# A change to a kernel

A Trainium2 kernel in raw Bass. Each change is traced through the code before it is run; then its result is given, and at the end why.

## The inputs

From the reference program:

~~~python
D_MODEL = 1024
BATCH = 1
SEQ = 512
DEPTH = 1
CHUNK = 64
D_MIX = D_MODEL
D_LRU = D_MIX // 2
LRU_BLOCKS = 8
LRU_BLOCK = D_LRU // LRU_BLOCKS
CONV_WIDTH = 4
LRU_C = 8.0
GLA_HEADS = 4
GLA_DV = (D_MIX - D_LRU) // GLA_HEADS
GLA_DK = GLA_DV // 2
GLA_K = GLA_HEADS * GLA_DK
GLA_V = GLA_HEADS * GLA_DV
GATE_RANK = 16
GATE_TAU = 16.0
D_FF = ((8 * D_MODEL // 3 + 255) // 256) * 256
EPS = 1e-6
SPLIT_SIZES = (D_LRU, D_LRU, GLA_K, GLA_K, GLA_V, GLA_V, GATE_RANK)
P_IN = sum(SPLIT_SIZES)
SPLIT_IDX = tuple(int(v) for v in np.cumsum(SPLIT_SIZES)[:-1])
DEPTH_2 = 2
N_A_LAYERS = DEPTH_2 // 2
N_B_LAYERS = DEPTH_2 - N_A_LAYERS
RMS_EPS = 1e-6
RET_HEADS = 4
RET_QK_DIM = D_MODEL // RET_HEADS
RET_V_DIM = 2 * D_MODEL // RET_HEADS
RET_CHUNK = 128
RET_IN = 2 * RET_HEADS * RET_QK_DIM + 2 * RET_HEADS * RET_V_DIM
FFN_HIDDEN = ((8 * D_MODEL + 3 * 256 - 1) // (3 * 256)) * 256
NSA_HEADS = 16
NSA_GROUPS = 4
NSA_REP = NSA_HEADS // NSA_GROUPS
NSA_HEAD_DIM = 64
def setup_inputs(seed=0):
    out = dict(first_inputs(seed))
    for name, value in second_inputs(seed + 1).items():
        if name != "x":
            out[name + "_2"] = value
    return out
def setup_inputs(seed=0):
    import zlib
    import numpy as np
    out = dict(_drawn_inputs(seed))
    spreads = {}
    factors = {'lru_ba': 8.0, 'lru_bi': 8.0}
    for name, (base, spread) in spreads.items():
        noise = np.random.default_rng([zlib.crc32(name.encode()), seed]).standard_normal(out[name].shape)
        drawn = base * np.exp(spread * noise) if base else spread * noise
        out[name] = __import__('jax').numpy.asarray(drawn.astype(out[name].dtype))
    for name, factor in factors.items():
        out[name] = (out[name] * factor).astype(out[name].dtype)
    return out
~~~

## The kernel

This version passes the check below. Parts that the changes do not touch are left out, as marked.

~~~python
from contextlib import ExitStack
import math
import concourse.bass as bass
import numpy as np
from concourse import mybir
F32 = mybir.dt.float32
F32R = mybir.dt.float32r
ACT = mybir.ActivationFunctionType
ALU = mybir.AluOpType
AX_X = mybir.AxisListType.X
S = 512
EPS = 1e-6
NEG = -1.0e30
GUARD = -1.0e20
TINY = 1.1754943508222875e-38
RAW_SLOTS = 3
W_SLOTS = 3
LOOK = 2
GEMM_BANKS = 4
VEC_NAMES = [
    ("norm1", 8), ("norm2", 8), ("final_norm", 8), ("mix_pre0", 8), ("mix_post0", 8), ("ffn_pre0", 8),
    ("ffn_post0", 8), ("kv_norm", 8), ("mix_pre1", 8), ("mix_post1", 8), ("ffn_pre1", 8), ("ffn_post1", 8),
    ("conv_w", 16), ("conv_b", 4), ("lru_ba", 4), ("lru_bi", 4), ("lru_lambda", 4), ("b_alpha", 2),
    ("gla_norm", 1), ("pe_k", 16), ("pe_v", 16),
]
VEC_AT = {}
_n = 0
for _name, _w in VEC_NAMES:
# ... lines 29 to 34 stand in the diff
    def __init__(self):
        self.units, self.first, self.bank, self._turn = [], {}, {}, 0
    def turn(self):
        b = self._turn
        self._turn = (b + 1) % GEMM_BANKS
        return b
    def tile(self, name, m, bank=None):
        kt = K_TILES[name]
        self.first[name, m] = len(self.units)
        self.bank[name, m] = self.turn() if bank is None else bank
        for k in range(0, kt, 8):
            self.units.append((name, m, k * 128, min(8, kt - k) * 128))
    def tokens(self, name, c):
        self.first[name, c] = len(self.units)
        for tt in range(4):
            self.bank[name, c, tt] = self.turn()
        for q in range(4):
            self.units.append((name, c, q * 1024, 1024))
    def end(self, name, m):
        return self.first[name, m] + (K_TILES[name] - 1) // 8
OPEN_IN = (0, 1, 16, 10)
def plan():
    p = Plan()
    for m in OPEN_IN + (11, 8, 9, 2, 3):
        p.tile("w_in_t", m)
    p.tokens("w_in_v", 0)
    for m in (12, 13, 14, 15, 4, 5, 6, 7):
        p.tile("w_in_t", m)
# ... lines 63 to 70 left out
    for h in range(4):
        for m in range(4):
            p.tile("ret_t", 8 * h + m)
        p.tokens("ret_v", h)
        for j in range(4):
            p.bank["scores", h, j] = p.turn()
        for m in range(4, 8):
            p.tile("ret_t", 8 * h + m)
# ... lines 79 to 86 left out
    for m in range(2, 8):
        p.tile("nsa_t", m, bank=7)
    for m in range(8):
        p.tile("nsa_out", m)
# ... lines 91 to 97 left out
    def did(self, *keys):
        self.count += 1
        for key in keys:
            self.value[key] = self.count
        return self.sem
# ... lines 103 to 107 left out
def build(nc, D, out):
    p = plan()
    n_units = len(p.units)
    with ExitStack() as ctx:
        def sem(name):
            return ctx.enter_context(nc.semaphore(name))
        def sb(name, shape, dt=F32, stack=ctx):
            return stack.enter_context(nc.sbuf_tensor(name, shape, dt))
        XT = sb("XT", [128, 8, S])
        AH = sb("AH", [128, 8, S], F32R)
        AL = sb("AL", [128, 8, S], F32R)
        RAW = [sb(f"RAW{i}", [128, 1024]) for i in range(RAW_SLOTS)]
        WH = [sb(f"WH{i}", [128, 1024], F32R) for i in range(W_SLOTS)]
        WL = [sb(f"WL{i}", [128, 1024], F32R) for i in range(W_SLOTS)]
# ... lines 122 to 133 left out
        BANK = [ctx.enter_context(nc.psum_tensor(f"bank{i}", [128, 512], F32)) for i in range(8)]
        with ExitStack() as ar:
# ... lines 136 to 138 left out
            LB = [[sb(f"LB{i}_{j}", [128, S], stack=ar) for j in range(5)] for i in range(2)]
# ... lines 140 to 173 left out
        with ExitStack() as ar:
# ... lines 175 to 193 left out
            SM = sb("SM", [128, 4, 4], stack=ar)
# ... lines 195 to 213 left out
        w_high, x_high, squared, rooted = (signal(n) for n in ("w_high", "x_high", "squared", "rooted"))
        free_a, lru_a, gla_a, gate_a, hid_a, ret_a, kv_a, exped, turned = (
            signal(n) for n in ("free_a", "lru_a", "gla_a", "gate_a", "hid_a", "ret_a", "kv_a", "exped", "turned"))
        w_low, x_low, added, inverse, stream = (signal(n) for n in ("w_low", "x_low", "added", "inverse", "stream"))
        free_v, lru_v, gla_v, gate_v, hid_v, ret_v, kv_v, scaled, mixed, set_v = (
            signal(n) for n in ("free_v", "lru_v", "gla_v", "gate_v", "hid_v", "ret_v", "kv_v", "scaled", "mixed",
                                "set_v"))
        zeroed = signal("zeroed")
        def freed(key):
            by = [s for s in (free_a, free_v, scaled, stream, mixed, gla_v, x_low) if key in s.value]
            return (by or [free_v])[0].at(key)
        def landed(u):
            return s_raw[u % RAW_SLOTS], 16 * (u // RAW_SLOTS + 1)
        def V(name, i=0, n=1):
            at = VEC_AT[name] + i
            return vec[:, at:at + n]
        lam = V("lru_lambda", 0, 4)
        ab, ee, sden, ss, s2, pol, mx = (small[:, 4 * i:4 * i + 4] for i in range(7))
        cneg, cpos = small[:, 28:32], small[:, 32:36]
        eps = small[:, 63:64]
        gain2, once, twice, both = small[:, 36:44], small[:, 44:48], small[:, 48:52], small[:, 52:56]
        ZT, msk = T[0], T[3]
        SUM2, SQ2 = T[0], (T[2], T[1])
        ROWS = [slice(tt * 128, (tt + 1) * 128) for tt in range(4)]
        ORDER = (0, 3, 1, 2)
        TURN_BANKS = (2, 3, 6)
# ... lines 240 to 245 stand in the diff
            for f in range(3):
                e.dma_start(XT[:, f, :], D["xT"][:, f * S:(f + 1) * S]).then_inc(s_x[f], 16)
                weights(e, f)
            for f in range(3, 8):
                e.dma_start(XT[:, f, :], D["xT"][:, f * S:(f + 1) * S]).then_inc(s_x[f], 16)
            for u in range(3, n_units):
                e.wait_ge(*w_high.at(u - RAW_SLOTS))
                e.wait_ge(*w_low.at(u - RAW_SLOTS))
                weights(e, u)
            for f in range(8):
                e.wait_ge(*stream.at(("out", f)))
                e.dma_start(out[f], XT[:, f, :]).then_inc(s_out, 16)
            e.wait_ge(s_out, 128)
        def weights(e, u):
            name, m, at, n = p.units[u]
            r = u % RAW_SLOTS
            e.dma_start(RAW[r][:, 0:n], D[name][m, :, at:at + n]).then_inc(s_raw[r], 16)
        def pool_program(e):
            e.memset(bd[:, :, :], 0.0).then_inc(zeroed.did("bd"))
            e.wait_ge(*zeroed.at("bd"))
            for i, name in enumerate(("lru_wa", "lru_wi")):
                for half in range(2):
                    rows = slice(64 * half, 64 * half + 64)
# ... lines 269 to 274 left out
            e.dma_start(DEC[:, :], D["decay"][0]).then_inc(s_dec, 16)
            e.wait_ge(*free_v.at(("distance", 1)))
            e.dma_start(D["scratch"], BV[:, :]).then_inc(s_scr, 16)
            for h in range(1, 4):
                e.wait_ge(*free_v.at(("scores", h - 1, 3)))
                e.dma_start(DEC[:, :], D["decay"][h]).then_inc(s_dec, 16)
            e.wait_ge(*matmul.at(("ffn2_out", 7)))
            e.dma_start(W1[:, :, :], D["cmp_w1"][0]).then_inc(s_w1, 16)
            e.dma_start(W2[:, :, :, :], D["cmp_w2"]).then_inc(s_w2, 16)
            e.wait_ge(s_scr, 16)
            e.wait_ge(*stream.at(("kv", 7)))
            bias_table(e, 0)
            bias_table(e, 1)
            e.wait_ge(*matmul.at(("hidden", 0, 1)))
            e.dma_start(W1[:, :, :], D["cmp_w1"][1]).then_inc(s_w1, 16)
            for g in range(2):
                e.wait_ge(*free_v.at(("att", A_GROUP * g + A_GROUP - 1)))
                bias_table(e, g + 2)
        def bias_table(e, g):
            src = bass.AP(D["scratch"].tensor, 4 * g * 640, [[1, 128], [640, 4], [1, 512]])
            e.dma_start(TT[g % 2][:, :, :], src).then_inc(s_tt[g % 2], 16)
        def tensor_program(e):
            tenant = {}
            def enter(b, key):
# ... lines 299 to 307 stand in the diff
                            enter(b, (name, m))
                        if k == 0:
                            e.wait_ge(*w_high.at(u))
                        if ready:
                            e.wait_ge(*ready[0](kk))
                    elif n == 1 and ready:
                        e.wait_ge(*ready[1](kk))
# ... lines 315 to 321 stand in the diff
                    elif n == 2 and k == 7:
                        t.then_inc(matmul.did(("unit", u)))
            def tile(name, m, x, ready=None):
                for kk in range(K_TILES[name]):
                    part(name, m, kk, x, ready)
            def tile_by_pass(name, m, x):
                for n in range(3):
                    for kk in range(8):
                        part(name, m, kk, x, passes=(n,))
            def three(name, ms, x, ready, after=None):
                for kk in range(8):
                    for m in ms:
                        part(name, m, kk, x, ready if m == ms[0] else None)
                    if after:
                        after(kk)
            def three_skewed(name, ms, x, ready, after):
                for kk, n in sorted(((kk, n) for kk in range(8) for n in range(3)),
                                    key=lambda q: (q[0] + 2 * q[1], q)):
                    part(name, ms[n], kk, x, ready if n == 0 else None)
                    if n == 0:
                        after(kk)
            def tokens(name, c, x):
                key = (name, c)
                for q in range(4):
                    u = p.first[key] + q
                    w = u % W_SLOTS
                    for tt in range(4):
                        b = p.bank[name, c, tt]
                        if q == 0:
                            enter(b, (name, c, tt))
                        for k in range(2):
                            kk, sl = 2 * q + k, slice(k * 512, (k + 1) * 512)
                            for n in range(3):
# ... lines 355 to 358 left out
                                wt, xx = (WH[w], x[0]) if n == 0 else (WH[w], x[1]) if n == 1 else (WL[w], x[0])
                                t = e.matmul(BANK[b][:, :], xx[:, kk, tt * 128:(tt + 1) * 128], wt[:, sl],
                                             start=kk == 0 and n == 0, stop=kk == 7 and n == 2)
# ... lines 362 to 405 left out
            def fourth(name, m, x, st, squares):
                n = 0
                for q in range(3):
                    for kk in range(8):
                        part(name, m, kk, x, passes=(q,))
# ... lines 411 to 415 left out
            A = (AH, AL)
            def split_of(st):
                return lambda kk: x_high.at((st, kk)), lambda kk: x_low.at((st, kk))
# ... lines 419 to 432 left out
            tile("w_in_t", 11, A)
            lru_gates(0)
            tile("w_in_t", 8, A)
# ... lines 436 to 440 left out
            tile("w_in_t", 9, A)
            lru_gates(1)
            tile("w_in_t", 2, A)
            tile("w_in_t", 3, A)
# ... lines 445 to 495 left out
            tile("w_in_t", 12, A)
            lru_gates(3)
            tile("w_in_t", 13, A)
            gla_update()
            tile("w_in_t", 14, A)
            gla_out(0)
            tile("w_in_t", 15, A)
            gla_sums(0)
            gla_out(1)
            tile("w_in_t", 4, A)
            gla_sums(1)
            tile("w_in_t", 5, A)
            tile("w_in_t", 6, A)
            gla_norm(0)
            gla_norm(1)
            tile("w_in_t", 7, A)
# ... lines 512 to 514 left out
            mixed_in = (lambda kk: hid_a.at(("m", kk)), lambda kk: hid_v.at(("m", kk)))
# ... lines 516 to 519 left out
            def ffn(n, st, squares):
# ... lines 521 to 526 left out
                ready = (lambda kk: hid_a.at((n, kk)), lambda kk: hid_v.at((n, kk)))
# ... lines 528 to 530 left out
            ffn(1, "f1", True)
            for h in range(4):
                if h == 0:
                    tile("ret_t", 0, A, split_of("ret"))
                    row_sums_of_both()
                    for kk in range(8):
                        part("ret_t", 1, kk, A)
                        if kk == 4:
                            spread("ret", rstok)
                    tile("ret_t", 2, A)
                    spread("end1", once)
                    tile("ret_t", 3, A)
                else:
                    for m in range(4):
                        tile("ret_t", 8 * h + m, A)
# ... lines 546 to 553 left out
                for j in range(4):
                    n = S - 128 * j
                    b = p.bank["scores", h, j]
# ... lines 557 to 564 left out
                tile("ret_t", 8 * h + 4, A)
# ... lines 566 to 575 left out
                tile("ret_t", 8 * h + 5, A)
                row_sums(("head", h), 4)
                tile("ret_t", 8 * h + 6, A)
                spread(("head", h), rso)
                tile("ret_t", 8 * h + 7, A)
            X = (RH, RL)
            tile("ret_out", 0, X, (lambda kk: hid_a.at(("r", kk)), lambda kk: hid_v.at(("r", kk))))
# ... lines 583 to 699 left out
                t.then_inc(matmul.did(("ot", f)))
            three("nsa_out", (0, 1, 2), A, split_of("o"))
            tile_by_pass("nsa_out", 3, A)
            for m in range(4, 8):
                tile("nsa_out", m, A)
            row_sums("nsa_out")
            spread("nsa_out", rstok)
            ffn(3, "f3", False)
            row_sums("end3")
            spread("end3", rstok)
        def scalar_program(e):
            prepared = [0]
            def ahead(u):
                while prepared[0] <= min(u, n_units - 1):
                    v = prepared[0]
                    prepared[0] += 1
                    n = p.units[v][3]
                    e.wait_ge(*landed(v))
                    if v >= W_SLOTS:
                        e.wait_ge(*matmul.at(("unit", v - W_SLOTS)))
                    e.activation(WH[v % W_SLOTS][:, 0:n], RAW[v % RAW_SLOTS][:, 0:n], ACT.Copy).then_inc(w_high.did(v))
            def before(name, m):
                ahead(p.first[name, m] + LOOK)
            def before_tokens(name, c):
# ... lines 724 to 730 stand in the diff
                        e.wait_ge(*matmul.at(("sums", st, f // 2 - 1)))
                    else:
                        e.wait_ge(*added.at((st, f // 2 - 1)))
                e.activation(SQ[f % 2][:, :], XT[:, f, :], ACT.Square).then_inc(squared.did((st, f)))
            def square_for_sum(st, f, src, *more):
                if f > 2:
                    e.wait_ge(*added.at((st, f - 2)))
                e.activation(SQ[f % 2][:, :] if f else ACC[:, :], src, ACT.Square).then_inc(
                    squared.did((st, f)), *more)
            def root(st, src, n, count, after):
                e.wait_ge(*after)
                e.activation(rtok[:, 0:n], src[:, 0:n], ACT.Sqrt, bias=eps, scale=1.0 / count).then_inc(
                    rooted.did(st))
            def from_bank4(st, n=4, count=1024):
                e.wait_ge(*matmul.at(("sums", st)))
                e.activation(rtok[:, 0:n], BANK[4][:, 0:n], ACT.Sqrt, bias=eps, scale=1.0 / count).then_inc(
                    free_a.did(("sums", st)))
            def fourth(name, m, st, squares):
                u = p.first[name, m]
                ahead(u)
                if squares:
                    from_bank4(st)
                else:
                    e.wait_ge(*free_v.at(("sums", st)))
                    e.activation(rtok[:, 0:4], sums[:, 0:4], ACT.Sqrt, bias=eps, scale=1.0 / 1024).then_inc(
# ... lines 756 to 771 left out
            e.activation(ee, ab, ACT.Exp, scale=-1.0).then_inc(lru_a.did("ee"))
            def lru_gates(f):
# ... lines 774 to 777 left out
                e.activation(r[:, :], BANK[6][:, :], ACT.Sigmoid, bias=V("lru_ba", f)).then_inc(
                    free_a.did(("lru_a", f)))
                e.wait_ge(*matmul.at(("lru_i", f)))
                e.activation(g[:, :], BANK[7][:, :], ACT.Sigmoid, bias=V("lru_bi", f)).then_inc(
                    free_a.did(("lru_i", f)))
            def lru_decay(f):
# ... lines 784 to 787 left out
                e.activation(a[:, :], r[:, :], ACT.Exp, scale=cneg[:, f:f + 1]).then_inc(lru_a.did(("a", f)))
                e.activation(tt[:, :], r[:, :], ACT.Tanh, scale=cpos[:, f:f + 1]).then_inc(lru_a.did(("t", f)))
# ... lines 790 to 796 left out
            for f in range(2):
                e.wait_ge(*matmul.at(("zf", f)))
                e.activation(BC[:, f, :], BANK[6 + f][:, :], ACT.Identity, bias=V("b_alpha", f)).then_inc(
# ... lines 800 to 803 left out
                e.activation(EG[:, f, :], EG[:, f, :], ACT.Exp, scale=-1.0).then_inc(gla_a.did(("exp", f)))
# ... lines 805 to 810 left out
            for f in range(2):
                e.wait_ge(*gla_v.at(("bc", f)))
                e.activation(DG[:, f, :], BC[:, f, :].rearrange("p (c t) -> p c t", t=64)[:, :, 63], ACT.Exp,
                             scale=1.0 / 16).then_inc(gla_a.did(("decay", f)))
                e.wait_ge(*gla_v.at(("df", f)))
                e.activation(EG[:, f, :], EG[:, f, :], ACT.Exp, scale=1.0 / 16).then_inc(gla_a.did(("kexp", f)))
# ... lines 817 to 820 left out
            for f in range(2):
                e.wait_ge(*matmul.at(("kt", f)))
                e.activation(KT[:, :, f * 128:(f + 1) * 128], BANK[6 + f][:, :].rearrange("p (a b) -> p a b", b=128),
                             ACT.Copy).then_inc(free_a.did(("kt", f)))
            before_tokens("w_in_v", 0)
            lru_gates(2)
            for tt in range(4):
# ... lines 828 to 830 left out
                e.activation(VG[:, tt, :], BANK[p.bank["w_in_v", 0, tt]][:, :], ACT.Copy,
                             scale=rstok[:, tt:tt + 1]).then_inc(free_a.did(("w_in_v", 0, tt)))
# ... lines 833 to 836 left out
            def gla_take(pr):
                for h in (2 * pr, 2 * pr + 1):
# ... lines 839 to 843 left out
                    e.activation(OG[h], BANK[6 + h % 2][:, :], ACT.Copy, scale=V("gla_norm")).then_inc(
# ... lines 845 to 850 left out
            def lru_high(f):
                e.wait_ge(*gate_v.at(("lru", f)))
                e.activation(MH[:, 4 + f, :], XP[f % 2][:, 0:S], ACT.Copy).then_inc(hid_a.did(("m", 4 + f)))
            def head_high(h):
                e.wait_ge(*gate_v.at(("gla", h)))
                e.activation(MH[:, h, :], T[h][:, :], ACT.Copy).then_inc(hid_a.did(("m", h)))
# ... lines 857 to 872 left out
            e.activation(rtok[:, 0:16], BANK[4][:, 0:16], ACT.Sqrt, bias=eps, scale=1.0 / 128).then_inc(
# ... lines 874 to 891 left out
            for f in range(8):
# ... lines 893 to 895 left out
                high("f1", f, "norm2")
                square_for_sum("f1", f, XT[:, f, :])
# ... lines 898 to 911 left out
            def hidden_high(n, j):
                e.wait_ge(*gate_v.at((n, j)))
                e.activation(HH[n][:, j, :], T[2 * (j % 2)][:, :], ACT.Copy).then_inc(hid_a.did((n, j)))
            def branch_out(name, st, key, f):
                b = p.bank[name, f]
# ... lines 917 to 921 left out
                e.activation(M[key][:, f, :], BANK[b][:, :], ACT.Copy).then_inc(free_a.did((name, f)))
# ... lines 923 to 925 left out
            def norm_in(st, gain):
                for f in range(8):
                    e.wait_ge(*stream.at((st, f)))
                    high(st, f, gain)
# ... lines 930 to 932 left out
            opening_ahead("ffn1_in")
            ahead(p.first["ffn1_in", 3])
            ffn_in(1, "f1", True)
            e.wait_ge(*set_v.at("gain2"))
            for f in range(8):
                three_units("ffn1_out", f)
                e.wait_ge(*free_v.at(("ffn1_out", f)))
                e.activation(AH[:, f, :], XT[:, f, :], ACT.Copy, scale=gain2[:, f:f + 1]).then_inc(
                    x_high.did(("ret", f)))
                square_for_sum("end1", f, XT[:, f, :])
                if f > 2:
                    e.wait_ge(*added.at(("gained", f - 2)))
                e.activation(SQ2[f % 2][:, :] if f else SUM2[:, :], XT[:, f, :], ACT.Square,
                             scale=V("final_norm", f)).then_inc(squared.did(("gained", f)))
            opening_ahead("ret_t")
            e.wait_ge(*matmul.at(("sums", "end1")))
            e.activation(rtok[:, 0:4], BANK[4][:, 0:4], ACT.Sqrt, bias=eps, scale=1.0 / 1024).then_inc(
                rooted.did("end1"))
            e.wait_ge(*inverse.at("twice"))
            e.activation(rtok[:, 4:8], twice, ACT.Sqrt, bias=eps, scale=1.0 / 1024).then_inc(rooted.did("ret"))
            for h in range(4):
                for m in range(4):
                    before("ret_t", 8 * h + m)
                before_tokens("ret_v", h)
                for tt in range(4):
# ... lines 958 to 960 left out
                    e.activation(VR[:, tt, :], BANK[p.bank["ret_v", h, tt]][:, :], ACT.Copy,
                                 scale=rstok[:, tt:tt + 1]).then_inc(free_a.did(("ret_v", h, tt)))
                before("ret_t", 8 * h + 4)
                for et in range(4):
# ... lines 965 to 967 left out
                    e.activation(OR[:, et, :], BANK[4 + et][:, :], ACT.Copy).then_inc(free_a.did(("or", h, et)))
                ret_silu(e, h, 0)
                before("ret_t", 8 * h + 5)
# ... lines 971 to 975 left out
                before("ret_t", 8 * h + 6)
                ret_silu(e, h, 2)
                before("ret_t", 8 * h + 7)
                ret_silu(e, h, 3)
                for et in range(4):
                    k = 4 * h + et
                    e.wait_ge(*gate_v.at(("ret", k)))
                    e.activation(RH[:, k, :], T[et][:, :], ACT.Copy).then_inc(hid_a.did(("r", k)))
# ... lines 984 to 986 left out
            opening_ahead("ffn2_in")
# ... lines 988 to 997 left out
            def halves(own_key, t, half, own, other, *waits):
                rows, rest = slice(64 * half, 64 * half + 64), slice(64 - 64 * half, 128 - 64 * half)
                if other is None:
                    e.activation(own[rows], t[rows], ACT.Copy).then_inc(kv_a.did(own_key))
                    return
                e.activation(own[rows], t[rows], ACT.Copy).then_inc(kv_a.did((own_key, "own")))
                e.activation(other[rest], t[rows], ACT.Copy).then_inc(kv_a.did(own_key))
# ... lines 1005 to 1011 left out
            for tt in range(4):
                e.wait_ge(*matmul.at(("kv_v", 0, tt)))
                e.activation(VS[:, tt, :], BANK[p.bank["kv_v", 0, tt]][:, :], ACT.Copy,
                             scale=rstok[:, tt:tt + 1]).then_inc(free_a.did(("kv_v", 0, tt)))
# ... lines 1016 to 1027 left out
            e.activation(KCH[:, :, 0:31], BANK[6][:, 0:128].rearrange("p (g n) -> p g n", g=4)[:, :, 0:31],
                         ACT.Copy).then_inc(kv_a.did("kc"))
# ... lines 1030 to 1045 left out
            for s in range(len(STEPS) + MIX):
                g, at = s // A_GROUP, s % A_GROUP
                if TURN <= s < len(STEPS) + TURN:
                    v = s - TURN
                    _, i, _, br = STEPS[v]
# ... lines 1051 to 1055 left out
                    e.activation(PT[v % NPT][0:k, 0:n], BANK[b][0:k, 0:n], ACT.Copy).then_inc(free_a.did(("turn", v)))
                if s < len(STEPS):
                    _, i, _, br = STEPS[s]
# ... lines 1059 to 1062 left out
                    e.activation(SS[s % NSS][:, 0:keys], SS[s % NSS][:, 0:keys], ACT.Exp, bias=NM[:, s % 8:s % 8 + 1],
                                 scale=-1.0, accum_out=SM[:, o, br:br + 1]).then_inc(exped.did(s))
# ... lines 1065 to 1068 left out
            for f in range(8):
                e.wait_ge(*matmul.at(("ot", f)))
                e.activation(AH[:, f, :], BANK[2 + f % 4][:, :], ACT.Copy).then_inc(x_high.did(("o", f)))
            before("nsa_out", 0)
            ahead(p.first["nsa_out", 2] + LOOK + 1)
            for f in range(8):
                if f > 2:
                    before("nsa_out", f)
                branch_out("nsa_out", "nsa_out", "nsa", f)
            opening_ahead("ffn3_in")
            from_bank4("nsa_out")
            norm_in("f3", "ffn_pre1")
            ffn_in(3, "f3", False)
            for f in range(8):
                three_units("ffn3_out", f)
                branch_out("ffn3_out", "end3", 3, f)
            from_bank4("end3")
        def ret_silu(e, h, et):
            e.wait_ge(*free_v.at(("ret_t", 8 * h + 4 + et)))
            e.activation(T[et][:, :], T[et][:, :], ACT.Silu).then_inc(gate_a.did(("ret", 4 * h + et)))
        def vector_program(e):
            prepared = [0]
            def ahead(u):
                while prepared[0] <= min(u, n_units - 1):
                    v = prepared[0]
                    prepared[0] += 1
                    n, r, w = p.units[v][3], v % RAW_SLOTS, v % W_SLOTS
                    e.wait_ge(*w_high.at(v))
                    e.tensor_tensor(WL[w][:, 0:n], RAW[r][:, 0:n], WH[w][:, 0:n], ALU.subtract).then_inc(w_low.did(v))
            def before(name, m):
                ahead(p.first[name, m] + LOOK)
            def before_tokens(name, c):
                for q in range(4):
                    ahead(p.first[name, c] + q + LOOK)
            def three_units(name, m):
                for k in range((K_TILES[name] + 7) // 8):
                    ahead(p.first[name, m] + k + LOOK)
            def opening_ahead(name):
# ... lines 1107 to 1114 stand in the diff
            def add_square(st, f):
                e.wait_ge(*squared.at((st, f)))
                if f > 1:
                    e.wait_ge(*added.at((st, f - 1)))
                e.tensor_tensor(ACC[:, :], ACC[:, :], SQ[f % 2][:, :], ALU.add).then_inc(added.did((st, f)))
            def add_gained(f):
                e.wait_ge(*squared.at(("gained", f)))
                if f > 1:
                    e.wait_ge(*added.at(("gained", f - 1)))
                e.tensor_tensor(SUM2[:, :], SUM2[:, :], SQ2[f % 2][:, :], ALU.add).then_inc(added.did(("gained", f)))
            def reduce_sums(st):
                e.wait_ge(*matmul.at(("sums", st, 3)))
                e.tensor_reduce(sums[:, :], BANK[4][:, 0:16].rearrange("p (a f) -> p a f", f=4), AX_X,
                                ALU.add).then_inc(free_v.did(("sums", st)))
            def invert(st, dst, n, after):
                e.wait_ge(*after)
                e.reciprocal(dst[:, 0:n], rtok[:, 0:n]).then_inc(inverse.did(st))
            def fourth(name, m, st, squares):
                u = p.first[name, m]
                ahead(u)
                invert(st, rstok, 4, free_a.at(("sums", st)) if squares else rooted.at(st))
                e.wait_ge(*matmul.at(("spread", st)))
                e.tensor_copy(RS[:, :], BANK[5][:, :]).then_inc(free_v.did(st))
                ahead(u + LOOK)
            def scaled_out(dst, name, m, key=None):
                e.wait_ge(*matmul.at((name, m)))
                e.tensor_tensor(dst, BANK[p.bank[name, m]][:, :], RS[:, :], ALU.mult).then_inc(free_v.did((name, m)))
# ... lines 1142 to 1144 left out
            e.tensor_tensor(gain2, V("final_norm", 0, 8), V("mix_pre0", 0, 8), ALU.mult).then_inc(set_v.did("gain2"))
# ... lines 1146 to 1167 left out
            def lru_conv(f):
                i = f % 2
                y, w = LB[i][0], V("conv_w", 4 * f, 4)
                e.wait_ge(*free_v.at(("w_in_t", f)))
                e.tensor_scalar(y[:, :], XP[i][:, 0:S], w[:, 0:1], V("conv_b", f), ALU.mult, ALU.add).then_inc(
# ... lines 1173 to 1194 left out
            def qk_evac(f):
                m = 8 + f
                e.wait_ge(*matmul.at(("w_in_t", m)))
                e.scalar_tensor_tensor((QG if f < 2 else KG)[:, f % 2, :], BANK[p.bank["w_in_t", m]][:, :],
# ... lines 1199 to 1203 left out
            e.tensor_tensor(ZT[0:16, :], BANK[p.bank["w_in_t", 16]][0:16, :], RS[0:16, :], ALU.mult).then_inc(
# ... lines 1205 to 1240 left out
            for f in range(2):
# ... lines 1242 to 1244 left out
                e.scalar_tensor_tensor(EG[:, f, :], BC[:, f, :], 0.0, EG[:, f, :], ALU.min, ALU.subtract).then_inc(
# ... lines 1246 to 1252 left out
                e.tensor_tensor(egv, bcv[:, :, 63:64].broadcast_to([128, 8, 64]), bcv, ALU.subtract).then_inc(
# ... lines 1254 to 1283 left out
            def gate_low(k, t, src):
                e.wait_ge(*hid_a.at(("m", k)))
                e.tensor_tensor(ML[:, k, :], src, MH[:, k, :], ALU.subtract).then_inc(hid_v.did(("m", k)))
# ... lines 1287 to 1332 left out
            def add_to_stream(name, f):
                e.wait_ge(*matmul.at((name, f)))
                e.tensor_tensor(XT[:, f, :], XT[:, f, :], BANK[p.bank[name, f]][:, :], ALU.add).then_inc(
                    free_v.did((name, f)))
            ahead(p.first["w_out", 2] + LOOK + 1)
            for f in range(8):
# ... lines 1339 to 1341 left out
                low("f1", f, "norm2")
                if 0 < f < 7:
                    add_square("f1", f)
# ... lines 1345 to 1360 left out
            def hidden(n, j):
# ... lines 1362 to 1366 left out
                e.tensor_tensor(HLO[n][:, j, :], a[:, :], HH[n][:, j, :], ALU.subtract).then_inc(hid_v.did((n, j)))
            def stream_in(st, scale, update, gain):
                scale(0)
                update(0)
                scale(1)
                low(st, 0, gain)
                update(1)
                scale(2)
                for f in range(1, 8):
# ... lines 1376 to 1379 left out
                    if f < 6:
                        scale(f + 2)
                    low(st, f, gain)
                add_pair(st, 3)
                reduce_sums(st)
            def post_norm(st, key, post, to):
                def scale(f):
                    if f == 0:
                        e.wait_ge(*matmul.at(("spread", st)))
                    e.scalar_tensor_tensor(M[key][:, f, :], M[key][:, f, :], V(post, f), BANK[5][:, :], ALU.mult,
                                           ALU.mult).then_inc(scaled.did((st, f), *([st] if f == 7 else [])))
                def update(f):
# ... lines 1392 to 1394 left out
                    e.tensor_tensor(XT[:, f, :], XT[:, f, :], M[key][:, f, :], ALU.add).then_inc(stream.did((to, f)))
                return scale, update
            opening_ahead("ffn1_in")
            ahead(p.first["ffn1_in", 3])
            ffn_in(1, "f1", True)
            for f in range(8):
                three_units("ffn1_out", f)
                add_to_stream("ffn1_out", f)
                e.wait_ge(*x_high.at(("ret", f)))
                e.scalar_tensor_tensor(AL[:, f, :], XT[:, f, :], gain2[:, f:f + 1], AH[:, f, :], ALU.mult,
                                       ALU.subtract).then_inc(x_low.did(("ret", f)))
# ... lines 1406 to 1408 left out
            opening_ahead("ret_t")
# ... lines 1410 to 1419 left out
            before("ret_t", 0)
            e.wait_ge(*matmul.at(("spread", "ret")))
            e.tensor_copy(RS[:, :], BANK[5][:, :]).then_inc(free_v.did("ret"))
            def rotate(h, what, dst, m):
                b0, b1 = BANK[p.bank["ret_t", m]], BANK[p.bank["ret_t", m + 1]]
                e.wait_ge(*matmul.at(("ret_t", m)))
# ... lines 1426 to 1434 left out
                e.tensor_tensor(T[1][:, :], b0[:, :], CS[:, 1, :], ALU.mult).then_inc(free_v.did(("ret_t", m)))
                e.wait_ge(*matmul.at(("ret_t", m + 1)))
                e.tensor_tensor(T[2][:, :], b1[:, :], CS[:, 1, :], ALU.mult).then_inc(ret_v.did((what, h, "even")))
                e.tensor_tensor(T[3][:, :], b1[:, :], CS[:, 0, :], ALU.mult).then_inc(free_v.did(("ret_t", m + 1)))
                e.wait_ge(*ret_v.at((what, h, "even")))
                e.tensor_tensor(dst[:, 0, :], T[0][:, :], T[2][:, :], ALU.subtract).then_inc(ret_v.did((what, h, 0)))
                e.wait_ge(*free_v.at(("ret_t", m + 1)))
                e.tensor_tensor(dst[:, 1, :], T[1][:, :], T[3][:, :], ALU.add).then_inc(ret_v.did((what, h, 1)))
            for h in range(4):
# ... lines 1444 to 1448 left out
                before("ret_t", 8 * h)
                before("ret_t", 8 * h + 1)
                rotate(h, "q", QR, 8 * h)
                before("ret_t", 8 * h + 2)
                before("ret_t", 8 * h + 3)
                rotate(h, "k", KR, 8 * h + 2)
                before_tokens("ret_v", h)
                if h == 0:
                    e.wait_ge(*matmul.at(("spread", "end1")))
                    for f in range(8):
                        e.scalar_tensor_tensor(XT[:, f, :], XT[:, f, :], V("final_norm", f), BANK[5][:, :], ALU.mult,
# ... lines 1460 to 1465 left out
                for j in range(4):
                    n = S - 128 * j
                    e.wait_ge(*matmul.at(("scores", h, j)))
                    e.tensor_tensor(ST[j][:, :], BANK[p.bank["scores", h, j]][:, 0:n], DEC[:, 0:n],
                                    ALU.mult).then_inc(free_v.did(("scores", h, j)))
                before("ret_t", 8 * h + 4)
                scaled_out(T[0][:, :], "ret_t", 8 * h + 4)
                before("ret_t", 8 * h + 5)
# ... lines 1474 to 1476 left out
                scaled_out(T[1][:, :], "ret_t", 8 * h + 5)
                before("ret_t", 8 * h + 6)
# ... lines 1479 to 1482 left out
                scaled_out(T[2][:, :], "ret_t", 8 * h + 6)
                before("ret_t", 8 * h + 7)
                scaled_out(T[3][:, :], "ret_t", 8 * h + 7)
                for et in range(4):
# ... lines 1487 to 1491 left out
                    e.tensor_tensor(RL[:, k, :], T[et][:, :], RH[:, k, :], ALU.subtract).then_inc(hid_v.did(("r", k)))
# ... lines 1493 to 1498 left out
            opening_ahead("ffn2_in")
# ... lines 1500 to 1509 left out
            def kv_tile(n):
# ... lines 1511 to 1518 left out
                for half in range(2):
                    k = 4 * (n // 2 - 2) + 2 * (n % 2) + half
                    own, rest = slice(64 * half, 64 * half + 64), slice(64 - 64 * half, 128 - 64 * half)
                    e.wait_ge(*kv_a.at((("k", k), "own")))
                    e.wait_ge(*free_v.at(("kv_t", n)))
                    e.tensor_tensor(KLL[own, k, :], t[own], KHH[own, k, :], ALU.subtract)
                    e.tensor_tensor(KLL[rest, k, :], t[own], KHH[own, k, :], ALU.subtract).then_inc(
                        kv_v.did(("k", k)))
            def windows(i):
                for g in range(4):
                    e.wait_ge(*free_v.at(("kv_t", 2 * i + g // 2)))
                    for par in range(2):
                        src = CK[64 * (g % 2):64 * (g % 2) + 64, 2 * i + g // 2, :]
                        win = bass.AP(src.tensor, src.offset + par, [src.ap[0], [2, 16], [16, 31]])
# ... lines 1533 to 1536 left out
                pe = V("pe_k" if i == 0 else "pe_v", 0, 16).rearrange("p (l o) -> p l o", o=1)
# ... lines 1538 to 1550 left out
            e.tensor_tensor(KCL[:, :, 0:31], BANK[6][:, 0:128].rearrange("p (g n) -> p g n", g=4)[:, :, 0:31],
                            KCH[:, :, 0:31], ALU.subtract).then_inc(free_v.did(("cmp", 0)))
# ... lines 1553 to 1555 left out
            e.tensor_tensor(T[3][0:48, :], BANK[p.bank["nsa_t", 8]][0:48, :], RS[0:48, :], ALU.mult).then_inc(
# ... lines 1557 to 1560 left out
            def query(n):
                g, t = n // 2, T[n % 4]
                e.wait_ge(*matmul.at(("nsa_t", n)))
                e.scalar_tensor_tensor(t[:, :], BANK[p.bank["nsa_t", n]][:, :], 0.125, RS[:, :], ALU.mult,
                                       ALU.mult).then_inc(free_v.did(("nsa_t", n)))
                for half in range(2):
                    own, rest = slice(64 * half, 64 * half + 64), slice(64 - 64 * half, 128 - 64 * half)
# ... lines 1568 to 1570 left out
                    e.tensor_tensor(q[rest], t[own], q[own], ALU.subtract).then_inc(kv_v.did(("q", 2 * n + half)))
# ... lines 1572 to 1578 left out
            def biased_scores(s):
# ... lines 1580 to 1582 left out
                bias = bass.AP(row.tensor, row.offset + 128 * i + (96 if br == 0 else 127),
# ... lines 1584 to 1591 left out
            def mix(k, br):
                g, i, r, _ = STEPS[3 * k]
# ... lines 1594 to 1607 left out
            def weigh(k):
                g, i, r, _ = STEPS[3 * k]
# ... lines 1610 to 1635 left out
            for f in range(8):
                e.wait_ge(*x_high.at(("o", f)))
                e.tensor_tensor(AL[:, f, :], BANK[2 + f % 4][:, :], AH[:, f, :], ALU.subtract).then_inc(
                    x_low.did(("o", f), ("ot", f)))
            before("nsa_out", 0)
            ahead(p.first["nsa_out", 2] + LOOK + 1)
            for f in range(8):
                if f > 2:
                    before("nsa_out", f)
                if 0 < f < 7:
                    add_square("nsa_out", f)
            opening_ahead("ffn3_in")
            invert("nsa_out", rstok, 4, free_a.at(("sums", "nsa_out")))
            stream_in("f3", *post_norm("nsa_out", "nsa", "mix_post1", "f3"), "ffn_pre1")
            ffn_in(3, "f3", False)
            branch_sums("ffn3_out", "end3")
            invert("end3", rstok, 4, free_a.at(("sums", "end3")))
            scale, update = post_norm("end3", 3, "ffn_post1", "out")
            for f in range(8):
                scale(f)
# ... lines 1656 to 1658 left out
        for program in (sync_program, pool_program, tensor_program, scalar_program, vector_program):
            program(Counting())
        for s in signals:
            s.counted()
        block = ctx.enter_context(nc.Block())
        @block.sync
        def _(eng):
            sync_program(eng)
        @block.scalar
        def _(eng):
            scalar_program(eng)
        @block.vector
        def _(eng):
            vector_program(eng)
        @block.tensor
        def _(eng):
            tensor_program(eng)
        @block.gpsimd
        def _(eng):
            pool_program(eng)
def feature_tiles(w, columns=None):
    w = w if columns is None else w[:, columns]
    k, m = w.shape
    if m % 128:
# ... lines 1683 to 1688 stand in the diff
def shape_constants():
    f32 = np.float32
    pos = np.arange(S, dtype=f32)
    theta = (f32(1.0) / np.power(f32(10000.0), np.linspace(0.0, 1.0, 128, dtype=f32))).astype(f32)
    ang = (theta[:, None] * pos[None, :]).astype(f32)
    cossin = np.concatenate([np.cos(ang), np.sin(ang)], axis=1).astype(f32)
    log_gamma = np.log(f32(1.0) - np.power(f32(2.0), f32(-5.0) - np.arange(4, dtype=f32))).astype(f32)
    rel = pos[None, :] - np.arange(128, dtype=f32)[:, None]
    decay = np.where(rel >= 0, np.exp(np.maximum(rel, 0.0)[None] * log_gamma[:, None, None]), 0.0) / 16.0
    dist = np.arange(640) - 127
    n = np.maximum(dist, 0)
    large = 16 + (np.log(np.maximum(n, 1).astype(f32) / f32(16)) / f32(math.log(8.0)) * f32(16)).astype(np.int32)
    bucket = np.where(n < 16, n, np.minimum(large, 31))
    onehot = (bucket[None, :] == np.arange(32)[:, None]) & (dist >= 0)[None, :]
    onehot = np.concatenate([onehot, (dist < 0)[None, :]], axis=0)
    return {"ident": np.eye(128, dtype=f32), "cossin": cossin, "decay": decay.astype(f32),
            "onehot": onehot.astype(f32)}
def laid_out(inp):
    a = {k: np.asarray(v) for k, v in inp.items()}
    cols = lambda v: v.reshape(-1, 128).T
    vecs = {
        "norm1": cols(a["norm1"][0]), "norm2": cols(a["norm2"][0]), "final_norm": cols(a["final_norm"]),
        "mix_pre0": cols(a["mix_norm_pre_2"][0]), "mix_post0": cols(a["mix_norm_post_2"][0]),
        "ffn_pre0": cols(a["ffn_norm_pre_2"][0]), "ffn_post0": cols(a["ffn_norm_post_2"][0]),
# ... lines 1713 to 1715 left out
        "conv_w": a["conv_w"][0].reshape(4, 4, 128).transpose(2, 1, 0).reshape(128, 16),
# ... lines 1717 to 1719 left out
        "pe_k": a["cmp_pe_k_2"].reshape(16, 128).T, "pe_v": a["cmp_pe_v_2"].reshape(16, 128).T,
    }
    c = shape_constants()
    d = {
        "xT": a["x"][0].reshape(S, 8, 128).transpose(2, 1, 0).reshape(128, 8 * S),
        "vec": np.concatenate([vecs[n] for n, _ in VEC_NAMES], axis=1),
        "ident": c["ident"], "cossin": c["cossin"], "decay": c["decay"],
        "onehot": np.concatenate(
            [c["onehot"], np.concatenate([a["rel_bias_2"], np.full((1, 16), NEG, np.float32)], axis=0)], axis=1),
# ... lines 1729 to 1731 left out
    d["w_in_t"] = feature_tiles(w, np.r_[0:1536, 2048:2576])
    d["w_in_v"] = token_tiles(w[:, 1536:2048])
    d["w_out"] = feature_tiles(a["w_out"][0][np.r_[512:1024, 0:512]])
    half = 2816
    gate_up = np.concatenate([np.r_[128 * j:128 * j + 128, half + 128 * j:half + 128 * j + 128] for j in range(22)])
    for n, (wi, wo) in enumerate(((a["w_ffn_in"][0], a["w_ffn_out"][0]), (a["ffn_w_in_2"][0], a["ffn_w_out_2"][0]),
                                  (a["ffn_w_in_2"][1], a["ffn_w_out_2"][1])), 1):
        d[f"ffn{n}_in"] = feature_tiles(wi, gate_up)
        d[f"ffn{n}_out"] = feature_tiles(wo)
    w = a["ret_w_in_2"][0]
    order = []
    for h in range(4):
        for base in (0, 1024):
            at = base + 256 * h
            order += [np.arange(at, at + 256, 2), np.arange(at + 1, at + 256, 2)]
        order.append(np.arange(4096 + 512 * h, 4096 + 512 * h + 512))
    d["ret_t"] = feature_tiles(w, np.concatenate(order))
    d["ret_v"] = token_tiles(w[:, 2048:4096])
    d["ret_out"] = feature_tiles(a["ret_w_out_2"][0])
    w = a["kv_w_2"]
    d["kv_t"] = feature_tiles(w, np.r_[0:512, 512:768, 1024:1280])
    d["kv_v"] = token_tiles(w[:, np.r_[768:1024, 1280:1536]])
    w = a["nsa_w_in_2"][0]
    d["nsa_t"] = feature_tiles(w)
    d["nsa_out"] = feature_tiles(a["nsa_w_out_2"][0])
    w1 = [a[n].reshape(16, 128, 256).transpose(1, 0, 2) for n in ("cmp_w1_k_2", "cmp_w1_v_2")]
    d["cmp_w1"] = np.stack(w1)
# ... lines 1759 to 1764 stand in the diff
    from concourse.bass_utils import run_bass_kernel_spmd as _run
    arrays = laid_out(inputs)
    nc = _bacc.Bacc("TRN2", target_bir_lowering=False, num_devices=1)
    D = {n: nc.dram_tensor("in_" + n, a.shape, F32, kind="ExternalInput").ap() for n, a in arrays.items()}
    D["scratch"] = nc.dram_tensor("scratch", (16, 640), F32, kind="Internal").ap()
    out = nc.dram_tensor("out", (8, 128, S), F32, kind="ExternalOutput").ap()
    build(nc, D, out)
    r = _run(nc, [{"in_" + n: a for n, a in arrays.items()}], core_ids=[0])
    got = np.asarray(r.results[0]["out"])
    return got.reshape(1024, S).T.reshape(1, S, 1024)
~~~

## The check

Each version is built for the chip and then run in the instruction-level simulator with its race detector on. The run must end, and the outputs must be finite and agree with the reference within bounds. A version can fail by a data race, a semaphore race, a deadlock, NaN or inf, wrong values, a read of memory that it has not written, or a refusal by the build. The simulator fills memory that was never written with NaN and refuses most reads of bytes that still belong to an earlier tile.

## Change 1, to the kernel above

~~~diff
--- before.py
+++ after.py
@@ -29,6 +29,8 @@
     VEC_AT[_name] = _n
     _n += _w
 NVEC = _n
+BESIDE = {"ffn2_in": 2, "ffn3_in": 2, "ret_t": 4, "w_in_t": 8}
+BACKWARD = ("f1", "f3")
 K_TILES = {"w_in_t": 8, "w_out": 8, "ffn1_in": 8, "ffn1_out": 22, "ret_t": 8, "ret_out": 16, "ffn2_in": 8,
            "ffn2_out": 22, "kv_t": 8, "nsa_t": 8, "nsa_out": 8, "ffn3_in": 8, "ffn3_out": 22}
 class Plan:
@@ -240,6 +242,10 @@
         STEPS = [(g, i, r, br) for g in range(4) for r in range(4) for i in ORDER for br in range(3)]
         TURN, MIX = 3, 6
         A_GROUP = len(STEPS) // 4
+        def backward(t):
+            return bass.AP(t.tensor, t.offset + S - 1, [t.ap[0], [-1, S]])
+        def tokens_of(st, t):
+            return backward(t) if st in BACKWARD else t
         def cols(i, br):
             return 7 + 8 * i if br == 0 else 128 * (i + 1)
         def sync_program(e):
@@ -299,9 +305,13 @@
                 if tenant.get(b) is not None:
                     e.wait_ge(*freed(tenant[b]))
                 tenant[b] = key
+            def block(wt, name, k):
+                r = BESIDE.get(name, 1)
+                whole = wt[:, :]
+                return bass.AP(whole.tensor, whole.offset + (k // r) * 128 * r + k % r, [whole.ap[0], [r, 128]])
             def part(name, m, kk, x, ready=None, passes=(0, 1, 2)):
                 kt, k, u = K_TILES[name], kk % 8, p.first[name, m] + kk // 8
-                b, w, sl = p.bank[name, m], u % W_SLOTS, slice(k * 128, (k + 1) * 128)
+                b, w = p.bank[name, m], u % W_SLOTS
                 for n in passes:
                     if n == 0:
                         if kk == 0:
@@ -315,7 +325,8 @@
                     elif n == 2 and k == 0:
                         e.wait_ge(*w_low.at(u))
                     wt, xx = (WH[w], x[0]) if n == 0 else (WH[w], x[1]) if n == 1 else (WL[w], x[0])
-                    t = e.matmul(BANK[b][:, :], wt[:, sl], xx[:, kk, :], start=kk == 0 and n == 0,
+                    t = e.matmul(BANK[b][:, :], block(wt, name, k), backward(xx[:, kk, :]) if name in ("ffn1_in", "ffn3_in") else xx[:, kk, :],
+                                 start=kk == 0 and n == 0,
                                  stop=kk == kt - 1 and n == 2)
                     if n == 2 and kk == kt - 1:
                         t.then_inc(matmul.did(("unit", u), (name, m)))
@@ -724,7 +735,8 @@
                 for q in range(4):
                     ahead(p.first[name, c] + q + LOOK)
             def high(st, f, gain):
-                e.activation(AH[:, f, :], XT[:, f, :], ACT.Copy, scale=V(gain, f)).then_inc(x_high.did((st, f)))
+                e.activation(tokens_of(st, AH[:, f, :]), XT[:, f, :], ACT.Copy, scale=V(gain, f)).then_inc(
+                    x_high.did((st, f)))
             def square_for_pair(st, f):
                 if f > 1:
                     if f % 2:
@@ -1107,8 +1119,8 @@
                 ahead(p.first[name, 0] + LOOK)
             def low(st, f, gain):
                 e.wait_ge(*x_high.at((st, f)))
-                e.scalar_tensor_tensor(AL[:, f, :], XT[:, f, :], V(gain, f), AH[:, f, :], ALU.mult,
-                                       ALU.subtract).then_inc(x_low.did((st, f)))
+                e.scalar_tensor_tensor(tokens_of(st, AL[:, f, :]), XT[:, f, :], V(gain, f),
+                                       tokens_of(st, AH[:, f, :]), ALU.mult, ALU.subtract).then_inc(x_low.did((st, f)))
             def add_pair(st, q):
                 e.wait_ge(*squared.at((st, 2 * q + 1)))
                 e.tensor_tensor(SQ[1][:, :], SQ[1][:, :], SQ[0][:, :], ALU.add).then_inc(added.did((st, q)))
@@ -1683,6 +1695,11 @@
         w = np.concatenate([w, np.zeros((k, 128 - m % 128), w.dtype)], axis=1)
         m = w.shape[1]
     return np.ascontiguousarray(w.reshape(k // 128, 128, m // 128, 128).transpose(2, 1, 0, 3).reshape(m // 128, 128, k))
+def side_by_side(t, name):
+    r = BESIDE[name]
+    m, _, k = t.shape
+    t = t.reshape(m, 128, k // (128 * r), r, 128)
+    return np.ascontiguousarray(t.transpose(0, 1, 2, 4, 3).reshape(m, 128, k))
 def token_tiles(w):
     k, m = w.shape
     return np.ascontiguousarray(w.reshape(8, 128, m // 512, 512).transpose(2, 1, 0, 3).reshape(m // 512, 128, 4096))
@@ -1759,6 +1776,8 @@
     w2 = [a[n].reshape(2, 128, 64).transpose(1, 0, 2) for n in ("cmp_w2_k_2", "cmp_w2_v_2")]
     w2 = np.stack(w2, axis=1)
     d["cmp_w2"] = np.concatenate([w2, w2], axis=3)
+    for name in BESIDE:
+        d[name] = side_by_side(d[name], name)
     return {k: np.ascontiguousarray(v) for k, v in d.items()}
 def kernel(**inputs):
     import concourse.bacc as _bacc
~~~

### Trace

1. The hunks in order.
- Constants: `BESIDE` maps `ffn2_in`, `ffn3_in`, `ret_t`, `w_in_t` to 2, 2, 4, 8. `BACKWARD` holds the stages `f1`, `f3`.
- In `build`: `backward(t)` makes a view with step -1 over S = 512. `tokens_of` applies it for the two stages.
- In `tensor_program`: `block(wt, name, k)` makes a strided view of WH or WL, and `sl` leaves `part`.
- The matmul in `part`: the stationary operand becomes `block(...)`, and the moving operand is reversed for `ffn1_in` and `ffn3_in`. The output stays `BANK[b][:, :]`.
- `high` on ScalarE: the AH output goes through `tokens_of`; `x_high` is still incremented.
- `low` on VectorE: the AL output and AH input go through `tokens_of`; XT is read forwards, and `x_low` is kept.
- Host: `side_by_side` permutes the last axis of a weight array, and `laid_out` applies it to the four names.

2. Host permutation. `feature_tiles` returns (m, 128, k), with position 128*kk + c holding K-block kk, output column c. `t.reshape(m, 128, k // (128 * r), r, 128)` splits kk into g = kk // r and j = kk % r. `transpose(0, 1, 2, 4, 3)` puts c before j, so element (kk, c) lands at g*128*r + c*r + j. All four names have 8 K-tiles, so k = 1024. The group counts are 4, 4, 2 and 1, each exact. The shape is unchanged, so the DRAM declaration and `D[name][m, :, at:at + n]` still fit.

3. Does `block` read that same layout? The offset is `(k // r) * 128 * r + k % r`, step r, count 128.
- `w_in_t`, r = 8: k = 0 reads 0, 8, ..., 1016; k = 4 reads 4, 12, ..., 1020; k = 7 reads 7, ..., 1023.
- `ret_t`, r = 4: k = 0 starts at 0; k = 5 starts at 512 + 1 = 513 and ends at 513 + 508 = 1021; k = 7 starts at 515 and ends at 1023.
- `ffn2_in`, r = 2: k = 3 starts at 257 and ends at 511; k = 7 starts at 769 and ends at 1023.
Each equals g*128*r + c*r + j for c from 0 to 127. The partition axis remains `whole.ap[0]`, so dim 0 alone carries the partitions. All reads stay inside the 1024-element row.

4. Do the other names keep their layout? `BESIDE.get(name, 1)` gives r = 1, offset k*128, step 1: the old `slice(k * 128, (k + 1) * 128)`. For `ffn1_out`, kt = 22, the last unit holds 6 blocks, or 768 elements. Its last k is 5, reading 640 to 767, inside the landed 768. `ret_out` has two full units. `ffn1_in` is absent from both `BESIDE` and the host permutation, hence contiguous on both sides.

5. Is a permuted weight consumed by a path without `block`? `tokens` still reads `wt[:, sl]` with its own `sl` as `slice(k * 512, (k + 1) * 512)`. Its printed arrays `w_in_v`, `ret_v` and `kv_v` are not in `BESIDE`. `tile`, `three`, `three_skewed`, `tile_by_pass` and `fourth` all call `part`. The preparation into WH and WL is elementwise over `0:n`, so a permuted row passes through with its order intact. Padding of `w_in_t` tile 16 happens in `feature_tiles` before the permutation; its zero columns simply land at strided places.

6. Readiness of the strided reads. A `w_in_t` k = 0 view now touches words across the whole slot. Could an early matmul read words not yet written? One activation writes `WH[v % W_SLOTS][:, 0:n]`, and pass 0 at k = 0 waits `w_high.at(u)`. Pass 2 at k = 0 waits `w_low.at(u)`, also signalled by one whole-row instruction. These waits cover all 1024 elements.
For reuse, unit v + 3 waits `matmul.at(("unit", v))`, which is incremented at k = 7, pass 2, or at the tile's last block. The Trainium skill states that matmuls complete in program order, so every earlier strided read of that unit has finished. In `three_skewed`, the unit increment still comes from that tile's kk = 7, n = 2, the last of its tile in the sort. RAW reuse waits both `w_high` and `w_low`, unchanged.

7. The reversed view. For `AH[:, f, :]` the offset inside a row is 512*f. `backward` starts at 512*f + 511 and ends at 512*f. For f = 0 that is 511 down to 0; f = 3, 2047 down to 1536; f = 7, 4095 down to 3584. Nothing goes below the tensor or past its row of 4096. The shape stays [128, 512], and the bytes covered are exactly those of the forward slice.

8. Are the tokens paired correctly? `high("f1", f, "norm2")` reads XT token t and writes AH position 511 - t. `low` pairs XT token t with AH read at 511 - t, forming the remainder of the same token, and writes AL at 511 - t. Token 0 uses 511, token 255 uses 256, token 511 uses 0. No printed activation or subtraction is in place, so reversal cannot overwrite unread input. `low` waits `x_high.at((st, f))` first.
The matmul for `ffn1_in` reads AH or AL from 511 down to 0, and its output column t therefore receives token t. The bank is written forwards, so RS and later elementwise work stay aligned.

9. Does every writer's stage match its matmul's name? `f1` is written by `high("f1", ...)` and `low("f1", ...)`; `ffn(1, "f1", True)` consumes it through `ffn1_in`. `f3` is written in `norm_in("f3", "ffn_pre1")`, which calls `high(st, f, gain)`, and in `stream_in("f3", ...)`, which calls `low(st, ...)`; `ffn(3, "f3", False)` consumes it. The body of `ffn` is left out, so how it chooses its matmuls is only visible through the readers and helper names. No printed consumer reads those stages forwards.
The reverse case: `ret` and `o` write AH and AL forwards directly; `ret_t` and `nsa_out` read them forwards. `ffn2_in` is in neither the moving-operand condition nor `BACKWARD`. Each side agrees.

10. Norm sums and overwrite order. `square_for_sum("f1", f, XT[:, f, :])` reads XT, not AH, so row sums keep token order. The `ret` writes to AH cover the same rows that the old reads covered, and the matmul completion relations remain. Reversal changes neither the footprint nor which semaphore is required.

11. Operand rules. ScalarE and VectorE write F32R elements in SBUF at 4-byte multiples; matmul operands are in SBUF and start at 4-byte multiples too. An output has 512 fp32 columns, exactly one bank. Is step -1 legal on Vector? The Trainium skill's Vector pages admit step ±1 even for a packed mode, and these fp32 streams do not need that mode. The AH, XT and AL tensor inputs have the same start partition, so no two-quadrant hazard arises. Steps 2, 4 and 8 along a weight row cross 16-byte lines at a rate that costs speed, not values. The Trainium skill does not state a contiguity condition for an F32R stationary operand, nor a ban on a negative moving step; that leaves a residual build doubt.

12. Name scope. `block` inside `tensor_program` is local, while `block = ctx.enter_context(nc.Block())` belongs to `build`; `@block.sync` uses the latter. `backward` and `tokens_of` are defined before the programs are called. `S` is global. The only printed old use of `sl` in `part` is replaced. `Counting()` traces the same increments as the real programs, and no wait or signal count changed.

13. Nothing found leads to a fault. The riskiest access is the reversed AH/AL moving read for `ffn1_in` and `ffn3_in`; it closes on `tokens_of(st, AH[:, f, :])` with `BACKWARD = ("f1", "f3")`. The strided weights close on `transpose(0, 1, 2, 4, 3)` against `(k // r) * 128 * r + k % r`. The forecast is a pass, with a small remainder for an operand restriction and the unseen body of `ffn`.

Verdict before the run: it passes the check (chance of passing: 86 in 100).

### Result

The version passed the check. It also gave the right result on a Trainium2 chip.

## Why change 1 passed

A near version was refused by the build:

~~~text
AssertionError: matmul: the stationary operand (lhsT) lowers to [[1024, 128], [-1, 128]], whose free dimension has a negative step; the compiler back end reads the stationary operand back to front, so lhsT cannot be reversed (the compiler back end: "RHS AP cannot have negative stride")
  line 538, in tensor_program: ffn(1, "f1", True)
  line 529, in ffn: three(fi, (0, 1, 2), A, split_of(st), None if squares else lambda f: pair_sums(st, f))
  line 341, in three: part(name, m, kk, x, ready if m == ms[0] else None)
  line 325, in part: t = e.matmul(BANK[b][:, :], block(wt, name, k), xx[:, kk, :], start=kk == 0 and n == 0,
~~~

From that version to this one (the hunks that bear on the fault; one other is left out):

~~~diff
--- before.py
+++ after.py
@@ -30,6 +30,6 @@
     _n += _w
 NVEC = _n
-ORDER_OF = {"ffn1_in": (1, True), "ffn2_in": (2, False), "ffn3_in": (2, True), "ret_t": (4, False),
-            "w_in_t": (8, False), "nsa_out": (8, True)}
+BESIDE = {"ffn2_in": 2, "ffn3_in": 2, "ret_t": 4, "w_in_t": 8}
+BACKWARD = ("f1", "f3")
 K_TILES = {"w_in_t": 8, "w_out": 8, "ffn1_in": 8, "ffn1_out": 22, "ret_t": 8, "ret_out": 16, "ffn2_in": 8,
            "ffn2_out": 22, "kv_t": 8, "nsa_t": 8, "nsa_out": 8, "ffn3_in": 8, "ffn3_out": 22}
@@ -243,4 +243,8 @@
         TURN, MIX = 3, 6
         A_GROUP = len(STEPS) // 4
+        def backward(t):
+            return bass.AP(t.tensor, t.offset + S - 1, [t.ap[0], [-1, S]])
+        def tokens_of(st, t):
+            return backward(t) if st in BACKWARD else t
         def cols(i, br):
             return 7 + 8 * i if br == 0 else 128 * (i + 1)
@@ -303,8 +307,7 @@
                 tenant[b] = key
             def block(wt, name, k):
-                r, back = ORDER_OF.get(name, (1, False))
+                r = BESIDE.get(name, 1)
                 whole = wt[:, :]
-                at = (k // r) * 128 * r + k % r + (127 * r if back else 0)
-                return bass.AP(whole.tensor, whole.offset + at, [whole.ap[0], [-r if back else r, 128]])
+                return bass.AP(whole.tensor, whole.offset + (k // r) * 128 * r + k % r, [whole.ap[0], [r, 128]])
             def part(name, m, kk, x, ready=None, passes=(0, 1, 2)):
                 kt, k, u = K_TILES[name], kk % 8, p.first[name, m] + kk // 8
@@ -323,5 +326,6 @@
                         e.wait_ge(*w_low.at(u))
                     wt, xx = (WH[w], x[0]) if n == 0 else (WH[w], x[1]) if n == 1 else (WL[w], x[0])
-                    t = e.matmul(BANK[b][:, :], block(wt, name, k), xx[:, kk, :], start=kk == 0 and n == 0,
+                    t = e.matmul(BANK[b][:, :], block(wt, name, k), backward(xx[:, kk, :]) if name in ("ffn1_in", "ffn3_in") else xx[:, kk, :],
+                                 start=kk == 0 and n == 0,
                                  stop=kk == kt - 1 and n == 2)
                     if n == 2 and kk == kt - 1:
@@ -732,5 +736,6 @@
                     ahead(p.first[name, c] + q + LOOK)
             def high(st, f, gain):
-                e.activation(AH[:, f, :], XT[:, f, :], ACT.Copy, scale=V(gain, f)).then_inc(x_high.did((st, f)))
+                e.activation(tokens_of(st, AH[:, f, :]), XT[:, f, :], ACT.Copy, scale=V(gain, f)).then_inc(
+                    x_high.did((st, f)))
             def square_for_pair(st, f):
                 if f > 1:
@@ -1115,6 +1120,6 @@
             def low(st, f, gain):
                 e.wait_ge(*x_high.at((st, f)))
-                e.scalar_tensor_tensor(AL[:, f, :], XT[:, f, :], V(gain, f), AH[:, f, :], ALU.mult,
-                                       ALU.subtract).then_inc(x_low.did((st, f)))
+                e.scalar_tensor_tensor(tokens_of(st, AL[:, f, :]), XT[:, f, :], V(gain, f),
+                                       tokens_of(st, AH[:, f, :]), ALU.mult, ALU.subtract).then_inc(x_low.did((st, f)))
             def add_pair(st, q):
                 e.wait_ge(*squared.at((st, 2 * q + 1)))
@@ -1692,8 +1697,8 @@
     return np.ascontiguousarray(w.reshape(k // 128, 128, m // 128, 128).transpose(2, 1, 0, 3).reshape(m // 128, 128, k))
 def side_by_side(t, name):
-    r, back = ORDER_OF[name]
+    r = BESIDE[name]
     m, _, k = t.shape
     t = t.reshape(m, 128, k // (128 * r), r, 128)
-    return np.ascontiguousarray((t[..., ::-1] if back else t).transpose(0, 1, 2, 4, 3).reshape(m, 128, k))
+    return np.ascontiguousarray(t.transpose(0, 1, 2, 4, 3).reshape(m, 128, k))
 def token_tiles(w):
     k, m = w.shape
~~~

The easiest place to break is the stationary operand. The message gives the rule: a free dimension with a negative step is refused there, because the back end reads lhsT back to front.

In the near version, `"ffn1_in": (1, True)` made `block` start 127 elements in and step -1. That is the message's `[[1024, 128], [-1, 128]]`, met at `ffn(1, "f1", True)`. Its `ffn3_in` and `nsa_out` entries carried the same flag; the build stopped before reaching them.

In this version `block` ends in `[whole.ap[0], [r, 128]]` with r of 1, 2, 4 or 8, so the step is always positive. The host's `transpose(0, 1, 2, 4, 3)` puts block j, column c at `c*r + j` within its group, and the view reads exactly that.

The reversal moved to the moving operand, which the build accepts. `high` and `low` write token t at 511 - t for `f1` and `f3`. `backward(xx[:, kk, :])` for `ffn1_in` and `ffn3_in` reads 511 down to 0, so output column t is token t again. Every reversed access keeps its old 512-element footprint, and the whole-row waits on `w_high` and `w_low` cover the strided reads.

The trace in hindsight. The forecast was right. Steps 3, 8 and 9 decided it: strided weights against the host layout, then reversed writes against reversed reads. Step 8 has one false statement: "No printed activation or subtraction is in place". The printed `e.activation(T[et][:, :], T[et][:, :], ACT.Silu)` is in place, and so is the subtraction that writes `EG[:, f, :]`. The reversed ones in `high` and `low` have separate inputs and outputs, and that suffices. Step 11 left open a negative moving step and a strided F32R stationary operand; the passing build and the chip run settle both for these shapes. It checked the stationary operand for contiguity but did not name the sign rule. It also lists AL among the tensor inputs, though `low` only writes it, and it charges a speed cost to step 2, though two fp32 elements at step 2 still share a 16-byte line; neither slip bears on the result. Step 9 rested partly on the left-out body of `ffn`, whose call to `three(fi, (0, 1, 2), A, ...)` the message now shows.

To carry over. When a change reverses or strides matmul operands, check the sign of the free step for each operand role: the message refuses a negative step on the stationary operand, while a reversed moving operand built and ran here. Then match each strided or reversed read to the layout its writer produced.
